# A change to a kernel

A Trainium2 kernel in raw Bass. Each change is traced through the code before it is run; then its result is given, and at the end why.

## The inputs

From the reference program:

~~~python
D_MODEL = 1024
BATCH = 1
SEQ = 512
DEPTH = 2
DEC_BATCH = 8
DEC_SEQ = 1
PAST_LEN = 4096
PAGE_SIZE = 128
N_ATT_LAYERS = (DEPTH + 1) // 2
N_CONV_LAYERS = DEPTH // 2
ATT_WIDTH = D_MODEL // 2
N_ATT_HEADS = 4
ATT_HD = ATT_WIDTH // (2 * N_ATT_HEADS)
Q_BLOCK = 128
N_BUCKETS = 32
MAX_DISTANCE = 128
RG_WIDTH = D_MODEL // 2
RG_BLOCKS = 8
RG_BD = RG_WIDTH // RG_BLOCKS
RG_CONV = 4
RG_C = 8.0
SC_WIDTH = D_MODEL
SC_CONV = 3
N_KEYS = 128
N_EXPERTS = N_KEYS * N_KEYS
PEER_HEADS = 8
PEER_KDIM = 256
PEER_TOPK = 16
PEER_BLOCK = 256
EPS = 1e-6
SPLIT_A = (ATT_WIDTH, 2 * ATT_WIDTH, 3 * ATT_WIDTH, 3 * ATT_WIDTH + RG_WIDTH)
IN_A_WIDTH = 3 * ATT_WIDTH + 2 * RG_WIDTH
kernel_name = "hybrid_diffattn_rglru_shortconv_peer_step"
~~~

The reference program's inputs, by name, type and shape:

~~~text
x_prompt: float32 [1, 512, 1024]
x_sample: float32 [8, 1, 1024]
cache_k: float32 [1, 320, 128, 4, 128]
cache_v: float32 [1, 320, 128, 4, 128]
page_table: int32 [8, 32]
state_rglru_h: float32 [1, 8, 512]
state_rglru_conv: float32 [1, 8, 3, 512]
state_sconv: float32 [1, 8, 2, 1024]
rel_bias: float32 [32, 4]
norm_mix: float32 [2, 1024]
norm_ffn: float32 [2, 1024]
norm_final: float32 [1024]
w_in_a: float32 [1, 1024, 2560]
w_out_a: float32 [1, 1024, 1024]
lambda_q1: float32 [1, 64]
lambda_k1: float32 [1, 64]
lambda_q2: float32 [1, 64]
lambda_k2: float32 [1, 64]
subln_g: float32 [1, 128]
rg_conv_w: float32 [1, 4, 512]
rg_conv_b: float32 [1, 512]
rg_wa: float32 [1, 8, 64, 64]
rg_ba: float32 [1, 512]
rg_wi: float32 [1, 8, 64, 64]
rg_bi: float32 [1, 512]
rg_lambda: float32 [1, 512]
w_in_c: float32 [1, 1024, 3072]
sc_conv_w: float32 [1, 3, 1024]
w_out_c: float32 [1, 1024, 1024]
peer_wq: float32 [2, 1024, 2048]
peer_keys: float32 [2, 8, 2, 128, 128]
peer_u: float32 [2, 16384, 1024]
peer_v: float32 [2, 16384, 1024]
~~~

## The kernel

This version passes the check below. Parts that the changes do not touch are left out, as marked.

~~~python
import math
from contextlib import ExitStack
import concourse.bass as bass
import numpy as np
from concourse import mybir
F32 = mybir.dt.float32
I32 = mybir.dt.int32
U32 = mybir.dt.uint32
ALU = mybir.AluOpType
ACT = mybir.ActivationFunctionType
AX = mybir.AxisListType
P = 128
D = 1024
KD = D // P
SEQ = 512
TILES = SEQ // P
DEC = 8
TOK = SEQ + DEC
HALF = TOK // 2
HEADS = 4
HD = 64
# ... lines 22 to 29 left out
PH = 8
TOPK = 16
NKEY = 128
NEXP = NKEY * NKEY
HC = 2 * PH
SEL = PH * TOPK
EPS = 1e-6
# ... lines 37 to 39 left out
BLK = 512
PG = 4
PSLOTS = 4
# ... lines 43 to 48 stand in the diff
    exact = BUCKETS // 2
    n = np.maximum(dist, 0)
    nf = np.maximum(n, 1).astype(np.float32)
# ... lines 52 to 54 left out
def shape_constants():
# ... lines 56 to 68 left out
    ident = np.eye(P, dtype=np.float32)
    sel = np.zeros((DEC, DEC, P), np.float32)
    for i in range(DEC):
# ... lines 72 to 78 stand in the diff
    return {"c_oh": oh, "c_ohd": ohd, "c_ident": ident, "c_sel": sel, "c_rep": rep, "c_small": small}
class Chain:
    def __init__(self, eng, sem):
        self.eng, self.sem, self.n = eng, sem, 0
    def __call__(self, ins):
        self.n += 1
        ins.then_inc(self.sem, 1)
        self.eng.wait_ge(self.sem, self.n)
    def clear(self):
        self.eng.sem_clear(self.sem)
        self.n = 0
def wait_apart(eng, go, sem, value):
    eng.wait_ge(sem, value)
    eng.sem_inc(go, 1)
def rows(t):
    return P if t < TILES else DEC
def cols(t):
    return slice(t * P, t * P + rows(t))
# ... lines 97 to 99 left out
def program(nc, ins, outs, ctx):
    def sb(name, shape, dt=F32):
        return ctx.enter_context(nc.sbuf_tensor(name, shape, dt))
    def sem(name):
        return ctx.enter_context(nc.semaphore(name))
# ... lines 105 to 124 stand in the diff
        assert off + n <= AREA, (off, shape)
        v = area[:, off:off + n]
        if len(shape) == 2:
            v = v.rearrange("p (a b) -> p a b", a=shape[0])
        elif len(shape) == 3:
# ... lines 130 to 135 stand in the diff
    xp = at(11776, RB, SEQ + RGC - 1)
    xd = at(13836, RB, DEC, RGC)
    grT = at(13964, RB, TOK)
# ... lines 139 to 166 left out
    cgT = at(0, KD, TOK)
    cxp = at(4160, KD, SEQ + SCC - 1)
# ... lines 169 to 205 stand in the diff
    xland = sem("xland")
    gland = sem("gland")
    gused = sem("gused")
    normed = sem("normed")
    dve_s, act_s, pool_s = sem("dve_s"), sem("act_s"), sem("pool_s")
    wland = [sem("wland0"), sem("wland1")]
    wused = sem("wused")
    aready, afree = sem("aready"), sem("afree")
    vready, vfree = sem("vready"), sem("vfree")
    stored = sem("stored")
    mixin = sem("mixin")
    rgst = sem("rgst")
    tpost = sem("tpost")
# ... lines 219 to 225 left out
    acts = sem("acts")
    scored = sem("scored")
# ... lines 228 to 235 stand in the diff
    geld = sem("geld")
    decs = sem("decs")
    repd = sem("repd")
    peerd = sem("peerd")
    sconst = sem("sconst")
    meansq, rstd, dnorm = sem("meansq"), sem("rstd"), sem("dnorm")
    headq, headd = sem("headq"), sem("headd")
# ... lines 243 to 254 stand in the diff
        for c, v in (("c_ident", ident[:, :]), ("c_sel", selb[:, :, :]), ("c_rep", rep[:, :]),
                     ("c_small", small[:, :]), ("prm", prm[:, :])):
            sp.dma_start(v, ins[c]).then_inc(consts, 16)
        for i, n in enumerate(("lambda_q1", "lambda_k1", "lambda_q2", "lambda_k2")):
            sp.dma_start(lamv[:, i, :], ins[n].broadcast_to([P, HD])).then_inc(consts, 16)
        sp.dma_start(h0s[:, :, :], ins["h0"]).then_inc(hland, 16)
        sp.dma_start(xd[:, :, :, 0:RGC - 1], ins["rgbuf"]).then_inc(hland, 16)
        x3 = ins["x_prompt"].rearrange("(t p) d -> p t d", p=P)
        sp.dma_start(xs[:, 0:TILES, :], x3).then_inc(xland, 16)
        sp.dma_start(xs[0:DEC, TILES, :], ins["x_sample"]).then_inc(xland, 16)
        nblk = [0]
        def weight(k=1):
            for _ in range(k):
                n = nblk[0]
                name, j = W_ORDER[n]
                if n >= 2:
                    sp.wait_ge(wused, n - 1)
                sp.dma_start(wr[:, n % 2, :, :], ins[name][j]).then_inc(wland[n % 2], 16)
                nblk[0] += 1
        weight(5)
        def page_loop(cache, g0):
            with sp.Fori(0, DEC) as b:
                for g in range(PAGES // PG):
                    wait_apart(sp, go, kfree, b * (PAGES // PG) + (g0 + g + 1))
                    for i in range(PG):
                        page = sp.value_load(ins["page_table"][0:1, bass.ds(b * PAGES + g * PG + i, 1)],
                                             min_val=0, max_val=NPHYS - 1)
                        sp.dma_start(pages[:, g % PSLOTS, i, :],
                                     cache[bass.ds(page * P, P), :]).then_inc(kland[g % PSLOTS], 16)
        page_loop(ins["cache_k"], 0)
        page_loop(ins["cache_v"], DEC * (PAGES // PG))
        for h in range(HEADS):
            sp.wait_ge(toepl, h + 1)
            sp.dma_start(ins["skew"][h], wide).then_inc(stored, 16)
            n_stores[0] += 1
            sp.wait_ge(stored, 16 * n_stores[0])
            n = SEQ + P - 1
            src = bass.AP(ins["skew"].tensor, h * P * n + P - 1, [[n - 1, P], [1, SEQ]])
# ... lines 293 to 302 stand in the diff
            sp.wait_ge(normed, 4 * (TILES + 1) + t + 1)
            dst = y3[:, t, :] if t < TILES else outs["y_sample"]
            sp.dma_start(dst, hn[0:rows(t), t, :]).then_inc(stored, 16)
            n_stores[0] += 1
        sp.wait_ge(stored, 16 * (n_stores[0]))
        sp.wait_ge(sconst, 16 * 10)
    @block.gpsimd
# ... lines 310 to 343 stand in the diff
        def abank():
            g = na[0]
            na[0] += 1
            if g >= 4:
                pe.wait_ge(afree, g - 3)
            return ps[g % 4]
        def vbank():
            g = nv[0]
            nv[0] += 1
            if g >= 4:
                pe.wait_ge(vfree, g - 3)
            return ps[4 + g % 4]
# ... lines 356 to 370 left out
        def natural(bank_of, ready, lhs):
# ... lines 372 to 377 left out
            pe.wait_ge(ready, (na if bank_of is abank else nv)[0])
            pe.sem_inc(wused, 1)
        def tlayout(bank_of, ready, counter):
            w = wblock()
            for c in range(BLK // P):
                for half in range(2):
                    b = bank_of()
                    for k in range(KD):
                        m = pe.matmul(b[:, 0:HALF], w[:, k, c * P:(c + 1) * P], hT[:, k, half * HALF:(half + 1) * HALF],
                                      start=(k == 0), stop=(k == KD - 1))
                    m.then_inc(ready, 1)
            pe.wait_ge(ready, counter[0])
# ... lines 390 to 395 stand in the diff
            natural(abank, aready, hT)
        for _ in range(2):
            tlayout(abank, aready, na)
        pe.wait_ge(afree, na[0])
        for t in range(TILES):
            for part in range(2):
# ... lines 402 to 405 left out
                m.then_inc(aready, 1)
        for b_ in range(DEC):
            b = abank()
            pe.matmul(b[:, :], selb[:, b_, :], z[0:DEC, TILES, 0:AW], start=True, stop=True).then_inc(aready, 1)
# ... lines 410 to 452 left out
        for h in range(HEADS):
# ... lines 454 to 473 left out
            pe.matmul(b[:, :], ones[:, :], sq, start=True, stop=True).then_inc(vready, 1)
        pe.wait_ge(rgst, 1)
        pe.wait_ge(sconst, 16 * 8)
        for m_ in range(2):
            for c in range(RB):
                for half in range(2):
                    b = abank()
                    pe.matmul(b[:, 0:HALF], wab[:, m_, c, :], xc[:, c, half * HALF:(half + 1) * HALF],
                              start=True, stop=True).then_inc(aready, 1)
        pe.wait_ge(mixin, 5)
        for _ in range(2):
            natural(vbank, vready, cat)
# ... lines 486 to 520 stand in the diff
        pe.wait_ge(afree, na[0])
        for _ in range(2):
            tlayout(abank, aready, na)
        for _ in range(2):
            tlayout(vbank, vready, nv)
        for _ in range(2):
            tlayout(abank, aready, na)
        pe.wait_ge(mixin, 6)
        for _ in range(2):
# ... lines 530 to 532 left out
    def _(act):
        na = [0]
        step = Chain(act, act_s)
        def take():
            g = na[0]
            na[0] += 1
            act.wait_ge(aready, g + 1)
            return ps[g % 4]
# ... lines 541 to 544 left out
        def t_out(norm):
            roots(norm)
            for t in range(TILES + 1):
                r = rows(t)
                for k0 in range(0, KD, 4):
                    b = take()
# ... lines 551 to 556 stand in the diff
        t_out(0)
        act.wait_ge(normed, TILES + 1)
        act.wait_ge(aready, na[0])
        for j in range(3):
            for t in range(TILES + 1):
                b = take()
                act.copy(z[0:rows(t), t, j * AW:(j + 1) * AW], b[0:rows(t), :]).then_inc(afree, 1)
        for j in range(2):
            for c in range(RB):
                b = take()
                if j == 0:
                    act.copy(xp[:, c, RGC - 1:RGC - 1 + HALF], b[:, 0:HALF]).then_inc(afree, 1)
                else:
                    act.copy(grT[:, c, 0:HALF], b[:, 0:HALF]).then_inc(afree, 1)
# ... lines 571 to 586 left out
        for t in range(TILES):
            for part in range(2):
                b = take()
                dst = (qT if part == 0 else kT)[:, :, cols(t)]
                src = b[:, :].rearrange("p (h c) -> p h c", h=HEADS)
# ... lines 592 to 645 left out
        for m_, dst in enumerate((gr_, gi_)):
            for c in range(RB):
                for half in range(2):
                    b = take()
                    o = PRM["ba" if m_ == 0 else "bi"] + c
                    act.activation(dst[:, c, half * HALF:(half + 1) * HALF], b[:, 0:HALF], ACT.Sigmoid,
                                   bias=prm[:, o:o + 1]).then_inc(afree, 1)
        act.wait_ge(afree, na[0])
# ... lines 654 to 656 left out
        act.activation(gg[:, :, :], grT[:, :, :], ACT.Gelu_apprx_tanh).then_inc(asm_, 1)
        act.wait_ge(headq, HEADS + 1)
        act.activation(gr_[:, :, :], gr_[:, :, :], ACT.Sqrt, scale=4.0).then_inc(headd, 1)
        act.wait_ge(rgst, 3)
        act.dma_start(outs["hs"], hs[:, :, SEQ - 1:TOK]).then_inc(tpost, 16)
        act.dma_start(outs["rgp"], xp[:, :, SEQ:SEQ + RGC - 1]).then_inc(tpost, 16)
        act.dma_start(outs["rgs"], xd[:, :, :, 1:RGC]).then_inc(tpost, 16)
        act.wait_ge(tpost, 16 * 7)
        def peer(l, norm):
# ... lines 666 to 698 stand in the diff
        next_gain(1)
# ... lines 700 to 702 left out
        act.wait_ge(afree, na[0])
        act.dma_start(cxd[:, :, :, 0:SCC - 1], ins["sbuf0"]).then_inc(sconst, 16)
        for dst in (cgT, None, bgT):
# ... lines 706 to 722 left out
    def _(dve):
        step = Chain(dve, dve_s)
        nv, nn = [0], [0]
        def take():
            g = nv[0]
            nv[0] += 1
            dve.wait_ge(vready, g + 1)
            return ps[4 + g % 4]
        def norm():
            n = nn[0]
            nn[0] += 1
# ... lines 734 to 740 stand in the diff
            step(dve.reciprocal(st[:, 40:40 + TILES + 1], st[:, 40:40 + TILES + 1]))
# ... lines 742 to 747 left out
        def add_out():
            for j in range(2):
                for t in range(TILES + 1):
# ... lines 751 to 753 left out
                    dve.tensor_tensor(x, x, b[0:r, :], ALU.add).then_inc(vfree, 1)
            dve.wait_ge(vfree, nv[0])
# ... lines 756 to 767 stand in the diff
        dve.wait_ge(sconst, 16 * 3)
# ... lines 769 to 779 left out
        dve.wait_ge(afree, A_QB)
# ... lines 781 to 901 left out
        dve.wait_ge(headd, HEADS + 1)
# ... lines 903 to 909 left out
        step(dve.tensor_tensor(hs[:, :, SEQ:TOK], hs[:, :, SEQ:TOK], u[:, :, SEQ:TOK], ALU.add))
        dve.sem_inc(rgst, 1)
# ... lines 912 to 918 stand in the diff
                step(dve.max_index(i16[0:r, hc, 0:8], v16[0:r, hc, 0:8], row))
                step(dve.match_replace(two, v16[0:r, hc, 0:8], row, LOW))
                step(dve.max(v16[0:r, hc, 8:16], two))
                step(dve.max_index(i16[0:r, hc, 8:16], v16[0:r, hc, 8:16], two))
            dve.sem_inc(scfree, 1)
            step(dve.tensor_copy(i16f[0:r, :, :], i16[0:r, :, :]))
            for h in range(PH):
                step(dve.tensor_tensor(cand[0:r, h, :].rearrange("p (a b) -> p a b", a=TOPK),
                                       v16[0:r, 2 * h, :].unsqueeze(2).broadcast_to([r, TOPK, TOPK]),
                                       v16[0:r, 2 * h + 1, :].unsqueeze(1).broadcast_to([r, TOPK, TOPK]), ALU.add))
                row, two, c = cand[0:r, h, :], sc2[0:r, :], c16[0:r, h * TOPK:(h + 1) * TOPK]
                step(dve.max(s16[0:r, h, 0:8], row))
                step(dve.max_index(c[:, 0:8], s16[0:r, h, 0:8], row))
                step(dve.match_replace(two, s16[0:r, h, 0:8], row, LOW))
                step(dve.max(s16[0:r, h, 8:16], two))
                step(dve.max_index(c[:, 8:16], s16[0:r, h, 8:16], two))
            step(dve.tensor_copy(gsum[0:r, :], s16[0:r, :, 0]))
            step(dve.tensor_tensor(s16[0:r, :, :], s16[0:r, :, :], gsum[0:r, :].unsqueeze(2).broadcast_to([r, PH, TOPK]),
                                   ALU.subtract))
            dve.sem_inc(dexs, 1)
            step(dve.tensor_scalar(chi[0:r, :], c16[0:r, :], 4, None, ALU.logical_shift_right))
# ... lines 940 to 972 stand in the diff
            b = take()
            step(dve.tensor_tensor(dsel.rearrange("p a h k -> p (a h) k"), b[:, 0:2 * SEL].rearrange("p (a k) -> p a k", k=TOPK),
                                   small[:, 16:32].unsqueeze(1).broadcast_to([P, 2 * PH, TOPK]), ALU.mult))
# ... lines 976 to 1013 stand in the diff
            dve.sem_inc(decs, 1)
            for c in range(2):
                b = take()
# ... lines 1017 to 1022 stand in the diff
        dve.wait_ge(afree, A_CG)
        for k in range(KD):
            b = take()
            dve.tensor_tensor(cxp[:, k, SCC - 1:SCC - 1 + HALF], b[:, 0:HALF], cgT[:, k, 0:HALF], ALU.mult)\
                .then_inc(vfree, 1)
            b = take()
            step(dve.tensor_tensor(cxp[:, k, SCC - 1 + HALF:SCC - 1 + SEQ], b[:, 0:SEQ - HALF], cgT[:, k, HALF:SEQ], ALU.mult))
            dve.tensor_tensor(cxd[:, k, :, SCC - 1], b[:, SEQ - HALF:HALF], cgT[:, k, SEQ:TOK], ALU.mult)\
                .then_inc(vfree, 1)
        dve.wait_ge(vfree, nv[0])
        dve.wait_ge(sconst, 16 * 9)
# ... lines 1034 to 1046 left out
def blocks(w, first=0, n=None):
# ... lines 1048 to 1061 left out
def kernel(**a):
# ... lines 1063 to 1086 left out
    prm[:, 33:] = chan(a["sc_conv_w"][0], KD).reshape(P, -1)
    f["prm"] = prm
# ... lines 1089 to 1094 stand in the diff
    nc = bacc.Bacc("TRN2", target_bir_lowering=False, num_devices=1)
    arrays, ins, outs = {}, {}, {}
    for name, v in f.items():
        v = np.ascontiguousarray(v)
        arrays[name + "_in"] = v
        ins[name] = nc.dram_tensor(name + "_in", v.shape, mybir.dt.from_np(v.dtype), kind="ExternalInput").ap()
    ins["skew"] = nc.dram_tensor("skew", [HEADS, P, SEQ + P - 1], F32).ap()
    for name, shape in OUTS.items():
        outs[name] = nc.dram_tensor(name, shape, F32, kind="ExternalOutput").ap()
# ... lines 1104 to 1115 left out
~~~

## The check

Each version is built for the chip and then run in the instruction-level simulator with its race detector on. The run must end, and the outputs must be finite and agree with the reference within bounds. A version can fail by a data race, a semaphore race, a deadlock, NaN or inf, wrong values, a read of memory that it has not written, or a refusal by the build. The simulator fills memory that was never written with NaN and refuses most reads of bytes that still belong to an earlier tile.

## Change 1, to the kernel above

~~~diff
--- before.py
+++ after.py
@@ -43,6 +43,14 @@
 GSLOTS = 8
 GBODY = 2 * GSLOTS
 LAST = SEL // GBODY
+GRP = 4
+DT = 2
+GT = TILES - DT
+NCH = NEXP // P
+RANGES = 4
+CH = NCH // RANGES
+CB = 4
+OT = DT * P // CH
 PRM = dict(conv_w=0, conv_b=16, ba=20, bi=24, lam=28, subln=32, sconv=33)
 NPRM = 33 + KD * SCC
 def bucket(dist):
@@ -72,7 +80,8 @@
         sel[i, i] = 1.0
     part = np.arange(P)
     rep = (part[None, :] // TOPK == np.arange(DEC)[:, None]).astype(np.float32)
-    small = np.zeros((P, 16 + 16 + DEC), np.float32)
+    small = np.zeros((P, 16 + 16 + DEC + P), np.float32)
+    small[:, 40:40 + P] = np.arange(P)
     small[:, 0:16] = np.arange(16)
     small[:, 16:32] = part[:, None] % TOPK == np.arange(16)[None, :]
     small[:, 32:32 + DEC] = part[:, None] // TOPK == np.arange(DEC)[None, :]
@@ -105,20 +114,17 @@
     xs = sb("xs", [P, TILES + 1, D])
     hn = sb("hn", [P, TILES + 1, D])
     hT = sb("hT", [P, KD, TOK])
-    wr = sb("wr", [P, 2, KD, BLK])
     gain = sb("gain", [P, D])
-    junk = sb("junk", [P, D])
     ident = sb("ident", [P, P])
     ones = sb("ones", [P, P])
-    selb = sb("selb", [DEC, DEC, P])
     rep = sb("rep", [DEC, P])
-    small = sb("small", [P, 16 + 16 + DEC])
+    small = sb("small", [P, 16 + 16 + DEC + P])
+    io128 = small[:, 40:40 + P]
     prm = sb("prm", [P, NPRM])
-    lamv = sb("lamv", [P, 4, HD])
     h0s = sb("h0s", [P, RB, DEC])
     st = sb("st", [P, 64])
     kq = sb("kq", [P, 160])
-    AREA = 26400
+    AREA = 36860
     area = sb("area", [P, AREA])
     def at(off, *shape):
         n = math.prod(shape)
@@ -130,6 +136,9 @@
             v = v.rearrange("p (a b c) -> p a b c", a=shape[0], b=shape[1])
         return v
     cat = hT
+    wr = area[:, 26400:26400 + 2 * KD * BLK].rearrange("p (s k c) -> p s k c", s=2, k=KD)
+    lamv = at(24000, 4, HD)
+    selb = area[0:DEC, 34600:34600 + DEC * P].rearrange("p (b c) -> p b c", b=DEC)
     z = at(0, TILES + 1, 3 * AW)
     qT = at(7680, HEADS, SEQ)
     kT = at(9728, HEADS, SEQ)
@@ -169,37 +178,47 @@
     cxd = at(8272, KD, DEC, SCC)
     bgT = at(8464, KD, TOK)
     cvT = at(12624, KD, TOK)
-    pq = at(0, HC, TOK)
-    keys = at(8320, HC, NKEY)
-    sc = at(10368, HC, NKEY)
-    sc2 = at(12416, 256)
-    v16 = at(12672, HC, TOPK)
-    i16 = area[:, 12928:13184].bitcast(U32).rearrange("p (a b) -> p a b", a=HC)
-    i16f = at(13184, HC, TOPK)
-    cand = at(13440, PH, 256)
-    s16 = at(15488, PH, TOPK)
-    c16 = area[:, 15616:15744].bitcast(U32)
-    chi = area[:, 15744:15872].bitcast(U32)
-    clo = area[:, 15872:16000].bitcast(U32)
-    hif = at(16000, SEL)
-    lof = at(16128, SEL)
-    e1f = at(16256, SEL)
-    e2f = at(16384, 2, SEL)
-    gsum = at(16640, PH)
-    eix = area[:, 16768:16768 + TILES * SEL].bitcast(I32).rearrange("p (a b) -> p a b", a=TILES)
-    gt = at(17280, TILES, SEL)
-    dots = at(17792, SEL)
-    coef = at(17920, SEL)
-    d16 = at(18048, GBODY)
-    ixs = area[:, 18064:18064 + 2 * GSLOTS].bitcast(I32)
-    ring = at(18080, GSLOTS, D)
-    xrep = at(10368, D)
-    dsel = at(11400, 2, PH, TOPK)
-    dex = at(11660, 2 * PH)
-    dix = area[:, 11680:11688].bitcast(I32)
-    ddot = at(11690, PH)
-    dcf = at(11700, PH)
-    dw = at(11720, PH, DEC)
+    wqs = [at(j * KD * BLK, KD, BLK) for j in range(4)]
+    keys = at(16384, HC, NKEY)
+    pq = at(18432, 2, HC, P)
+    sc = at(22528, HC, NKEY)
+    sc2 = at(24576, 256)
+    v16 = at(24832, HC, TOPK)
+    i16 = area[:, 25088:25344].bitcast(U32).rearrange("p (a b) -> p a b", a=HC)
+    i16f = at(25344, HC, TOPK)
+    cand = at(25600, PH, 256)
+    s16 = at(27648, PH, TOPK)
+    c16 = area[:, 27776:27904].bitcast(U32)
+    chi = area[:, 27904:28032].bitcast(U32)
+    clo = area[:, 28032:28160].bitcast(U32)
+    hif = at(28160, SEL)
+    lof = at(28288, SEL)
+    e1f = at(28416, SEL)
+    e2f = at(28544, 2, SEL)
+    e2s = at(28808, SEL)
+    gsum = at(28800, PH)
+    dsel = at(25600, 2, PH, TOPK)
+    eT = at(29000, 3, DT * P)
+    eix = area[:, 29768:29768 + GT * SEL].bitcast(I32).rearrange("p (a b) -> p a b", a=GT)
+    gt = at(30024, GT, SEL)
+    dots = at(30280, SEL)
+    coef = at(30408, SEL)
+    d16 = at(30536, GBODY)
+    ixs = area[:, 30552:30568].bitcast(I32)
+    dex = at(30568, 2 * PH)
+    dix = area[:, 30584:30592].bitcast(I32)
+    ddot = at(30592, PH)
+    dcf = at(30600, PH)
+    dw = at(30608, PH, DEC)
+    G = [at(i * CH * DT * P, CH, DT * P) for i in range(2)]
+    us = [at(16384 + i * D, KD, P) for i in range(4)]
+    vs = [at(20480 + i * D, D) for i in range(2)]
+    e2oh = [at(22528 + i * OT * P, OT, P) for i in range(2)]
+    e1oh = [at(24576 + i * OT * CH, OT, CH) for i in range(2)]
+    ga = at(25088, 2, DT * P)
+    cT = at(25600, 2, DT * P)
+    ring = [at(30700 + i * D, D) for i in range(6)] + [at(26112 + i * D, D) for i in range(2)]
+    xrep = at(16384, D)
     ps = [ctx.enter_context(nc.psum_tensor(f"ps{i}", [P, 512], F32)) for i in range(8)]
     go = sem("go")
     consts = sem("consts")
@@ -228,8 +247,21 @@
     scfree = sem("scfree")
     chosen = sem("chosen")
     expd = sem("expd")
-    rland = [sem(f"rland{i}") for i in range(GSLOTS)]
+    rland = [sem(f"rland{i}") for i in range(2)]
     rfree = sem("rfree")
+    wqland = sem("wqland")
+    efree = sem("efree")
+    uland = [sem(f"uland{i}") for i in range(4)]
+    vland = [sem(f"vland{i}") for i in range(2)]
+    uready = sem("uready")
+    gelud = sem("gelud")
+    mulr = sem("mulr")
+    vdn = sem("vdn")
+    oready = sem("oready")
+    gready = sem("gready")
+    gevac = sem("gevac")
+    ydone, yfree = sem("ydone"), sem("yfree")
+    peerover = sem("peerover")
     dexs = sem("dexs")
     keyl = sem("keyl")
     dotd = sem("dotd")
@@ -243,12 +275,12 @@
     lamq, lamd, hland = sem("lamq"), sem("lamd"), sem("hland")
     block = ctx.enter_context(nc.Block())
     W_ORDER = [("w_in_a", j) for j in range(5)] + [("w_out_a", j) for j in range(2)] + \
-              [("wq0", j) for j in range(4)] + [("w_in_c", j) for j in (2, 3, 4, 5, 0, 1)] + \
-              [("w_out_c", j) for j in range(2)] + [("wq1", j) for j in range(4)]
+              [("w_in_c", j) for j in (2, 3, 4, 5, 0, 1)] + [("w_out_c", j) for j in range(2)]
     A_QB = 2 * (TILES + 1) + 3 * (TILES + 1) + 2 * 2 * RB + 2 * TILES + DEC + 1
-    A_PEER = 2 * (TILES + 1) + 2 * HC + 4 * (TILES + 1) + 2
+    A_PEER = 2 * (TILES + 1) + HC // 4 * (TILES + 1) * 2 + DT + 2
     A_CG = A_QB + 2 * HEADS + 2 * HEADS * TILES + 4 * RB + A_PEER + 2 * (TILES + 1) + 2 * KD
     A_BG = A_CG + 2 * KD
+    GROUPS = GT * 2 * SEL // GRP + 2 * PH // GRP
     n_stores = [0]
     @block.sync
     def _(sp):
@@ -293,10 +325,26 @@
             sp.dma_start(bias[:, h, :], src).then_inc(pt_, 16)
             sp.wait_ge(pt_, 16 * (h + 1))
         weight(2)
-        weight(4)
+        def tables(l):
+            sp.wait_ge(mixin, 5 + l)
+            sp.wait_ge(tpost, 16 * (7 + l))
+            sp.wait_ge(sconst, 16 * (8 + 2 * l))
+            for j in range(4):
+                sp.dma_start(wqs[j], ins[f"wq{l}"][j]).then_inc(wqland, 16)
+            sp.wait_ge(chosen, (l + 1) * (TILES + 2))
+            with sp.Fori(0, NCH // CB) as j:
+                for c in range(CB):
+                    wait_apart(sp, go, uready, j * CB + (l * NCH + c + 1))
+                    sp.dma_start(us[c], ins[f"peer_ut{l}"][bass.ds(j * (CB * P) + c * P, P), :, :])\
+                        .then_inc(uland[c], 16)
+                    wait_apart(sp, go, vdn, j * CB + (l * NCH + c + 1))
+                    sp.dma_start(vs[c % 2], ins[f"peer_v{l}"][bass.ds(j * (CB * P) + c * P, P), :])\
+                        .then_inc(vland[c % 2], 16)
+        tables(0)
+        sp.wait_ge(peerover, 1)
         weight(6)
         weight(2)
-        weight(4)
+        tables(1)
         assert nblk[0] == len(W_ORDER)
         y3 = outs["y_prompt"].rearrange("(t p) d -> p t d", p=P)
         for t in range(TILES + 1):
@@ -310,34 +358,33 @@
     def _(pool):
         pool.memset(ones[:, :], 1.0).then_inc(go, 1)
         pool.wait_ge(go, 1)
+        def group(l, what, idx, half):
+            for i in range(GRP):
+                r = half * GRP + i
+                pool.indirect_dma_start(ring[r], None, ins[what + str(l)],
+                                        bass.IndirectOffsetOnAxis(ap=idx[:, i:i + 1], axis=0)).then_inc(rland[half], 16)
         def gathers(l, what, tile_ix, g0):
-            tab = ins[what + str(l)]
             with pool.Fori(0, LAST) as i:
                 pool.sem_clear(pool_s)
+                for n in range(GBODY // GRP):
+                    if n % 2 == 0:
+                        o = n // 2 * GSLOTS
+                        pool.tensor_copy(ixs[:, o:o + GSLOTS], tile_ix[:, bass.ds(i * GBODY + o, GSLOTS)])\
+                            .then_inc(pool_s, 1)
+                    wait_apart(pool, go, rfree, i * (GBODY // GRP) + (g0 + n + 1))
+                    pool.wait_ge(pool_s, n // 2 + 1)
+                    group(l, what, ixs[:, n * GRP:(n + 1) * GRP], n % 2)
+        for l in range(2):
+            base = l * GROUPS
+            pool.wait_ge(chosen, (l + 1) * (TILES + 2))
+            for t in range(GT):
+                gathers(l, "peer_u", eix[:, t, :], base + t * 2 * SEL // GRP)
+                gathers(l, "peer_v", eix[:, t, :], base + (t * 2 + 1) * SEL // GRP)
+            g0 = base + GT * 2 * SEL // GRP
+            for n, what in enumerate(("peer_u", "peer_v")):
                 for half in range(2):
-                    o = half * GSLOTS
-                    pool.tensor_copy(ixs[:, o:o + GSLOTS], tile_ix[:, bass.ds(i * GBODY + o, GSLOTS)])\
-                        .then_inc(pool_s, 1)
-                    for r in range(GSLOTS):
-                        wait_apart(pool, go, rfree, i * GBODY + (g0 + o + r + 1))
-                        pool.wait_ge(pool_s, half + 1)
-                        pool.indirect_dma_start(ring[:, r, :], None, tab,
-                                                bass.IndirectOffsetOnAxis(ap=ixs[:, o + r:o + r + 1], axis=0))\
-                            .then_inc(rland[r], 16)
-        for l in range(2):
-            base = l * (TILES * 2 * SEL + 2 * PH)
-            for t in range(TILES):
-                pool.wait_ge(chosen, l * (TILES + 2) + t + 1)
-                gathers(l, "peer_u", eix[:, t, :], base + t * 2 * SEL)
-                gathers(l, "peer_v", eix[:, t, :], base + t * 2 * SEL + SEL)
-            g0 = base + TILES * 2 * SEL
-            pool.wait_ge(chosen, l * (TILES + 2) + TILES + 2)
-            for n, what in enumerate(("peer_u", "peer_v")):
-                for h in range(PH):
-                    pool.wait_ge(rfree, g0 + n * PH + h + 1)
-                    pool.indirect_dma_start(ring[:, h, :], None, ins[what + str(l)],
-                                            bass.IndirectOffsetOnAxis(ap=dix[:, h:h + 1], axis=0))\
-                        .then_inc(rland[h], 16)
+                    pool.wait_ge(rfree, g0 + 2 * n + half + 1)
+                    group(l, what, dix[:, half * GRP:(half + 1) * GRP], half)
     @block.tensor
     def _(pe):
         na, nv, nb = [0], [0], [0]
@@ -390,6 +437,9 @@
             pe.sem_inc(wused, 1)
         pe.wait_ge(consts, 16 * 9)
         pe.wait_ge(go, 1)
+        pe.sem_inc(uready, 4)
+        pe.sem_inc(vdn, 2)
+        pe.sem_inc(gready, 2)
         transposes(0)
         pe.wait_ge(afree, na[0])
         for _ in range(3):
@@ -486,35 +536,106 @@
         def peer(l, norm):
             transposes(norm)
             pe.wait_ge(afree, na[0])
-            for _ in range(4):
-                tlayout(abank, aready, na)
-            pe.wait_ge(afree, na[0])
+            pe.wait_ge(wqland, 64 * (l + 1))
             pe.wait_ge(keyl, 16 * (l + 1))
-            for t in range(TILES + 1):
+            def queries(t):
                 for g in range(HC // 4):
                     b = abank()
                     for c in range(4):
-                        hc = 4 * g + c
-                        m = pe.matmul(b[0:rows(t), c * P:(c + 1) * P], pq[:, hc, cols(t)], keys[:, hc, :],
-                                      start=True, stop=True)
+                        for k in range(KD):
+                            m = pe.matmul(b[:, c * P:c * P + rows(t)], wqs[g][:, k, c * P:(c + 1) * P], hT[:, k, cols(t)],
+                                          start=(k == 0), stop=(k == KD - 1))
                     m.then_inc(aready, 1)
+                return na[0]
+            def scores(t, got):
+                pe.wait_ge(afree, got)
+                for g in range(HC // 4):
+                    b = abank()
+                    for c in range(4):
+                        m = pe.matmul(b[0:rows(t), c * P:(c + 1) * P], pq[:, t % 2, 4 * g + c, 0:rows(t)],
+                                      keys[:, 4 * g + c, :], start=True, stop=True)
+                    m.then_inc(aready, 1)
+            def turn(t):
+                pe.wait_ge(chosen, l * (TILES + 2) + t + 1)
+                b = abank()
+                for i, v in enumerate((e1f, e2s, coef)):
+                    m = pe.transpose(b[:, i * P:(i + 1) * P], v, ident[:, :])
+                m.then_inc(aready, 1)
+            q = [queries(0), queries(1)]
+            scores(0, q[0])
+            q.append(queries(2))
+            scores(1, q[1])
+            turn(0)
+            q.append(queries(3))
+            scores(2, q[2])
+            turn(1)
+            q.append(queries(4))
+            scores(3, q[3])
+            scores(4, q[4])
             pe.wait_ge(chosen, l * (TILES + 2) + TILES + 1)
+            b = vbank()
+            pe.matmul(b[:, 0:2 * SEL], rep[:, :], e2f[0:DEC, :, :], start=True, stop=True).then_inc(vready, 1)
+            pe.wait_ge(vfree, nv[0])
+            pe.wait_ge(afree, na[0])
+            pe.wait_ge(chosen, (l + 1) * (TILES + 2))
+            for i in range(4):
+                pe.matmul(ps[2 + i][:, :], ones[:, :], cT[:, :, :], start=True, stop=False, skip_group_check=True)
+            def first(n, c):
+                wait_apart(pe, go, gelud, n + 1)
+                wait_apart(pe, go, uland[c], (n - c) * 4 + 16)
+                for k in range(KD):
+                    m = pe.matmul(ps[c % 2][:, 0:DT * P], us[c][:, k, :], hT[:, k, 0:DT * P],
+                                  start=(k == 0), stop=(k == KD - 1))
+                m.then_inc(uready, 1)
+            def second(n, c):
+                wait_apart(pe, go, mulr, n + 3)
+                wait_apart(pe, go, vland[c % 2], (n - c) * 8 + 16 * (c // 2 + 1))
+                for t in range(DT):
+                    for h in range(2):
+                        m = pe.matmul(ps[2 + 2 * t + h][:, :], cT[:, c % 2, t * P:(t + 1) * P],
+                                      vs[c % 2][:, h * 512:(h + 1) * 512], start=False, stop=False, skip_group_check=True)
+                m.then_inc(vdn, 1)
+            def gates(n, c):
+                wait_apart(pe, go, oready, n + 1)
+                wait_apart(pe, go, gevac, n + 1)
+                for i in range(OT):
+                    m = pe.matmul(ps[6 + c % 2][:, i * CH:(i + 1) * CH], e2oh[c % 2][:, i, :], e1oh[c % 2][:, i, :],
+                                  start=True, stop=True)
+                m.then_inc(gready, 1)
+            with pe.Fori(0, CH // CB) as j:
+                for c in range(CB):
+                    gates(j * CB + (l * NCH + c), c)
+            first(l * NCH, 0)
+            def chunks(j, r, more=True):
+                for c in range(CB):
+                    n = j * CB + (l * NCH + r * CH + c)
+                    if more or c < CB - 1:
+                        first(n + 1, (c + 1) % CB)
+                    if r < RANGES - 1:
+                        gates(n + CH, c)
+                    second(n, c)
+            for r in range(RANGES):
+                with pe.Fori(0, CH // CB - (r == RANGES - 1)) as j:
+                    chunks(j, r)
+            chunks(CH // CB - 1, RANGES - 1, more=False)
+            pe.wait_ge(vdn, (l + 1) * NCH + 2)
+            pe.sem_inc(ydone, 1)
+            pe.wait_ge(yfree, l + 1)
             for c in range(2):
                 b = abank()
                 pe.matmul(b[:, :], rep[:, :], hn[0:DEC, TILES, c * 512:(c + 1) * 512], start=True, stop=True)\
                     .then_inc(aready, 1)
-            b = vbank()
-            pe.matmul(b[:, 0:2 * SEL], rep[:, :], e2f[0:DEC, :, :], start=True, stop=True).then_inc(vready, 1)
             pe.wait_ge(decs, l + 1)
             b0, b1 = vbank(), vbank()
             for h in range(PH):
-                use = (l + 1) * (TILES * 2 * SEL // GSLOTS + 2)
-                pe.wait_ge(rland[h], 16 * use)
+                if h % GRP == 0:
+                    pe.wait_ge(rland[h // GRP], 64 * (l + 1) * (GROUPS // 2))
                 for c, b in enumerate((b0, b1)):
-                    m = pe.matmul(b[0:DEC, :], dw[:, h, :], ring[:, h, c * 512:(c + 1) * 512],
+                    m = pe.matmul(b[0:DEC, :], dw[:, h, :], ring[h][:, c * 512:(c + 1) * 512],
                                   start=(h == 0), stop=(h == PH - 1))
-                m.then_inc(rfree, 1)
-            pe.wait_ge(rfree, (l + 1) * (TILES * 2 * SEL + 2 * PH) + GSLOTS)
+                if h % GRP == GRP - 1:
+                    m.then_inc(rfree, 1)
+            pe.wait_ge(rfree, (l + 1) * GROUPS + 2)
             pe.sem_inc(vready, 2)
         peer(0, 1)
         transposes(2)
@@ -551,6 +672,8 @@
                     act.copy(hT[:, k0:k0 + 4, cols(t)],
                              b[:, :].rearrange("p (k c) -> p k c", k=4)[:, :, 0:r]).then_inc(afree, 1)
         act.dma_start(gain[:, :], ins["gain0"].broadcast_to([P, D])).then_inc(gland, 16)
+        act.sem_inc(gelud, 2)
+        act.sem_inc(gevac, 2)
         act.wait_ge(lamq, 1)
         step(act.activation(st[:, 8:10], st[:, 8:10], ACT.Exp))
         act.activation(st[:, 24:28], st[:, 24:28], ACT.Exp).then_inc(lamd, 1)
@@ -666,33 +789,77 @@
             act.wait_ge(mixin, 5 + l)
             act.dma_start(keys[:, :, :], ins[f"keys{l}"]).then_inc(keyl, 16)
             t_out(norm)
-            for j in range(4):
-                for c in range(BLK // P):
-                    for half in range(2):
-                        b = take()
-                        act.copy(pq[:, j * 4 + c, half * HALF:(half + 1) * HALF], b[:, 0:HALF]).then_inc(afree, 1)
-            for t in range(TILES + 1):
+            def queries(t):
+                for g in range(HC // 4):
+                    b = take()
+                    act.copy(pq[:, t % 2, 4 * g:4 * g + 4, 0:rows(t)],
+                             b[:, :].rearrange("p (a c) -> p a c", a=4)[:, :, 0:rows(t)]).then_inc(afree, 1)
+            def scores(t):
                 if l * (TILES + 1) + t:
                     act.wait_ge(scfree, l * (TILES + 1) + t)
                 for g in range(HC // 4):
                     b = take()
-                    m = act.copy(sc[0:rows(t), 4 * g:4 * g + 4, :],
-                                 b[0:rows(t), :].rearrange("p (a c) -> p a c", a=4))
-                    m.then_inc(afree, 1)
+                    act.copy(sc[0:rows(t), 4 * g:4 * g + 4, :],
+                             b[0:rows(t), :].rearrange("p (a c) -> p a c", a=4)).then_inc(afree, 1)
                 act.wait_ge(afree, na[0])
                 act.sem_inc(peerd, 1)
+            def exps(t):
                 act.wait_ge(dexs, l * (TILES + 1) + t + 1)
                 act.activation(s16[0:rows(t), :, :], s16[0:rows(t), :, :], ACT.Exp).then_inc(geld, 1)
-            act.wait_ge(scfree, (l + 1) * (TILES + 1))
+            def turn(t):
+                b = take()
+                step(act.copy(eT[:, :, t * P:(t + 1) * P], b[:, 0:3 * P].rearrange("p (a c) -> p a c", a=3)))
+                act.sem_inc(afree, 1)
+                act.sem_inc(efree, 1)
+            queries(0)
+            queries(1)
+            scores(0)
+            queries(2)
+            exps(0)
+            scores(1)
+            turn(0)
+            queries(3)
+            exps(1)
+            scores(2)
+            turn(1)
+            queries(4)
+            exps(2)
+            scores(3)
+            exps(3)
+            scores(4)
+            exps(4)
+            def gelu(n, c):
+                wait_apart(act, go, uready, n + 5)
+                wait_apart(act, go, mulr, n + 1)
+                act.activation(ga[:, c % 2, :], ps[c % 2][:, 0:DT * P], ACT.Gelu_apprx_tanh).then_inc(gelud, 1)
+            def gates(n, c, tok):
+                wait_apart(act, go, gready, n + 3)
+                r = (n0[0] // CH) % 2
+                act.copy(G[r][:, :, bass.ds(tok, OT)],
+                         ps[6 + c % 2][:, 0:OT * CH].rearrange("p (t e) -> p e t", t=OT)).then_inc(gevac, 1)
+            n0 = [0]
+            with act.Fori(0, CH // CB) as j:
+                for c in range(CB):
+                    gates(j * CB + (l * NCH + c), c, j * (CB * OT) + c * OT)
+            for r in range(RANGES):
+                n0[0] = (r + 1) * CH
+                with act.Fori(0, CH // CB) as j:
+                    for c in range(CB):
+                        n = j * CB + (l * NCH + r * CH + c)
+                        gelu(n, c)
+                        if r < RANGES - 1:
+                            gates(n + CH, c, j * (CB * OT) + c * OT)
+                if r % 2 == 0:
+                    act.wait_ge(dotd, l * (GT + 1) + r // 2 + 1)
+                    act.activation(dots[:, :], dots[:, :], ACT.Gelu_apprx_tanh).then_inc(acts, 1)
+            act.wait_ge(yfree, l + 1)
             for c in range(2):
                 b = take()
                 act.copy(xrep[:, c * 512:(c + 1) * 512], b[:, :]).then_inc(afree, 1)
             act.wait_ge(afree, na[0])
             act.sem_inc(repd, 1)
-            for t in range(TILES + 1):
-                act.wait_ge(dotd, l * (TILES + 1) + t + 1)
-                src = dots[:, :] if t < TILES else ddot[:, :]
-                act.activation(src, src, ACT.Gelu_apprx_tanh).then_inc(acts, 1)
+            act.wait_ge(dotd, (l + 1) * (GT + 1))
+            act.activation(ddot[:, :], ddot[:, :], ACT.Gelu_apprx_tanh).then_inc(acts, 1)
         def next_gain(n):
             act.wait_ge(gused, n)
             act.dma_start(gain[:, :], ins[f"gain{n}"].broadcast_to([P, D])).then_inc(gland, 16)
@@ -734,7 +901,7 @@
             dve.wait_ge(gland, 16 * (n + 1))
             for t in range(TILES + 1):
                 r = rows(t)
-                step(dve.tensor_tensor_reduce(junk[0:r, :], xs[0:r, t, :], xs[0:r, t, :], 1.0 / D, EPS,
+                step(dve.tensor_tensor_reduce(hn[0:r, t, :], xs[0:r, t, :], xs[0:r, t, :], 1.0 / D, EPS,
                                               ALU.mult, ALU.add, st[0:r, 40 + t:41 + t]))
             dve.sem_inc(meansq, 1)
             dve.wait_ge(rstd, n + 1)
@@ -756,12 +923,14 @@
         step(dve.memset(st[:, :], 1.0))
         dve.wait_ge(consts, 16 * 9)
         for i in range(2):
-            step(dve.tensor_tensor_reduce(junk[:, 0:HD], lamv[:, 2 * i, :], lamv[:, 2 * i + 1, :], 1.0, 0.0,
+            step(dve.tensor_tensor_reduce(lamv[:, 2 * i, :], lamv[:, 2 * i, :], lamv[:, 2 * i + 1, :], 1.0, 0.0,
                                           ALU.mult, ALU.add, st[:, 8 + i:9 + i]))
         lam_ = prm[:, PRM["lam"]:PRM["lam"] + RB]
         step(dve.scalar_tensor_tensor(st[:, 24:28], lam_, -1.0, lam_, ALU.mult, ALU.min))
         dve.sem_inc(lamq, 1)
-        dve.sem_inc(rfree, GSLOTS)
+        dve.sem_inc(rfree, 2)
+        dve.sem_inc(mulr, 2)
+        dve.sem_inc(efree, 1)
         dve.wait_ge(xland, 32)
         norm()
         step(dve.memset(xp[:, :, 0:RGC - 1], 0.0))
@@ -912,7 +1081,7 @@
         step(dve.tensor_tensor(cat[:, HEADS:HEADS + RB, :], hs, gg, ALU.mult))
         dve.sem_inc(mixin, 1)
         add_out()
-        def choose(r):
+        def choose(r, wait_places):
             for hc in range(HC):
                 row, two = sc[0:r, hc, :], sc2[0:r, 0:NKEY]
                 step(dve.max(v16[0:r, hc, 0:8], row))
@@ -940,33 +1109,60 @@
             step(dve.tensor_scalar(clo[0:r, :], c16[0:r, :], 15, None, ALU.bitwise_and))
             step(dve.tensor_copy(hif[0:r, :], chi[0:r, :]))
             step(dve.tensor_copy(lof[0:r, :], clo[0:r, :]))
+            wait_places()
             big = cand[0:r, :, :].rearrange("p h (k j) -> p h k j", j=TOPK)
             flat = cand[0:r, :, :].rearrange("p h (k j) -> p (h k) j", j=TOPK)
-            for half, (pos, dst) in enumerate(((hif, e1f[0:r, :]), (lof, e2f[0:r, 0, :]))):
+            for half, (pos, dst) in enumerate(((hif, e1f[0:r, :]), (lof, e2s[0:r, :]))):
                 step(dve.tensor_tensor(flat, pos[0:r, :].unsqueeze(2).broadcast_to([r, SEL, TOPK]),
                                        small[0:r, 0:16].unsqueeze(1).broadcast_to([r, SEL, TOPK]), ALU.is_equal))
                 idx = i16f[0:r, :, :].rearrange("p (h c) j -> p h c j", c=2)[:, :, half, :]
                 step(dve.tensor_tensor(big, big, idx.unsqueeze(2).broadcast_to([r, PH, TOPK, TOPK]), ALU.mult))
                 step(dve.tensor_reduce(dst, flat, AX.X, ALU.add))
-            step(dve.scalar_tensor_tensor(e2f[0:r, 0, :], e1f[0:r, :], float(NKEY), e2f[0:r, 0, :], ALU.mult, ALU.add))
+            step(dve.scalar_tensor_tensor(e2f[0:r, 0, :], e1f[0:r, :], float(NKEY), e2s[0:r, :], ALU.mult, ALU.add))
         def gates(r, dst):
             step(dve.tensor_reduce(gsum[0:r, :], s16[0:r, :, :], AX.X, ALU.add))
             step(dve.reciprocal(gsum[0:r, :], gsum[0:r, :]))
             step(dve.tensor_tensor(dst, s16[0:r, :, :], gsum[0:r, :].unsqueeze(2).broadcast_to([r, PH, TOPK]), ALU.mult))
+        def onehots(n, c, r, tok):
+            wait_apart(dve, go, gready, n + 1)
+            iota = io128[:, r * CH:(r + 1) * CH].unsqueeze(1).broadcast_to([P, OT, CH])
+            k = step.n + 1
+            dve.tensor_tensor(e1oh[c % 2], iota, eT[:, 0, bass.ds(tok, OT)].unsqueeze(2).broadcast_to([P, OT, CH]),
+                              ALU.is_equal).then_inc(dve_s, 1)
+            dve.tensor_tensor(e2oh[c % 2], io128[:, :].unsqueeze(1).broadcast_to([P, OT, P]),
+                              eT[:, 1, bass.ds(tok, OT)].unsqueeze(2).broadcast_to([P, OT, P]), ALU.is_equal)\
+                .then_inc(dve_s, 1)
+            step.n += 2
+            dve.wait_ge(dve_s, k)
+            dve.tensor_tensor(e1oh[c % 2], e1oh[c % 2],
+                              eT[:, 2, bass.ds(tok, OT)].unsqueeze(2).broadcast_to([P, OT, CH]), ALU.mult)\
+                .then_inc(dve_s, 1)
+            step.n += 1
+            dve.wait_ge(dve_s, step.n)
+            dve.sem_inc(oready, 1)
         def peer(l):
             norm()
-            with dve.Fori(0, TILES) as t:
+            per = TILES + 2
+            with dve.Fori(0, DT) as t:
                 step.clear()
                 wait_apart(dve, go, peerd, t + (l * (TILES + 1) + 1))
-                choose(P)
+                choose(P, lambda: wait_apart(dve, go, efree, t + (l * DT + 1)))
                 wait_apart(dve, go, geld, t + (l * (TILES + 1) + 1))
+                gates(P, coef.rearrange("p (h k) -> p h k", h=PH))
+                dve.sem_inc(chosen, 1)
+            dve.wait_ge(efree, (l + 1) * DT + 1)
+            with dve.Fori(0, GT) as t:
+                step.clear()
+                wait_apart(dve, go, peerd, t + (l * (TILES + 1) + DT + 1))
+                choose(P, lambda: None)
+                wait_apart(dve, go, geld, t + (l * (TILES + 1) + DT + 1))
                 gates(P, coef.rearrange("p (h k) -> p h k", h=PH))
                 step(dve.tensor_copy(gt[:, bass.ds(t, 1), :].rearrange("p a c -> p (a c)"), coef))
                 step(dve.tensor_copy(eix[:, bass.ds(t, 1), :].rearrange("p a c -> p (a c)"), e2f[:, 0, :]))
                 dve.sem_inc(chosen, 1)
             step.clear()
             dve.wait_ge(peerd, (l + 1) * (TILES + 1))
-            choose(DEC)
+            choose(DEC, lambda: None)
             dve.wait_ge(geld, (l + 1) * (TILES + 1))
             gates(DEC, e2f[0:DEC, 1, :].rearrange("p (h k) -> p h k", h=PH))
             dve.sem_inc(chosen, 1)
@@ -976,38 +1172,73 @@
             dve.sem_inc(vfree, 1)
             step(dve.tensor_reduce(dex, dsel.rearrange("p a h k -> p (a h) k"), AX.X, ALU.add))
             step(dve.tensor_copy(dix[:, :], dex[:, 0:PH]))
+            step(dve.memset(cT[:, :, :], 0.0))
             dve.sem_inc(chosen, 1)
-            use0 = l * (TILES * 2 * SEL // GSLOTS + 2)
-            for t in range(TILES):
-                with dve.Fori(0, LAST) as i:
+            with dve.Fori(0, CH // CB) as j:
+                step.clear()
+                for c in range(CB):
+                    onehots(j * CB + (l * NCH + c), c, 0, j * (CB * OT) + c * OT)
+            for r in range(RANGES):
+                t, values = DT + r // 2, r % 2 == 1
+                acc = (xs[:, t, :], hn[:, t, :])
+                if values:
+                    dve.wait_ge(acts, HEADS + l * (GT + 1) + r // 2 + 1)
+                    step(dve.tensor_tensor(coef[:, :], dots[:, :], gt[:, r // 2, :], ALU.mult))
+                    step(dve.memset(acc[1], 0.0))
+                dve.wait_ge(gevac, l * NCH + (r + 1) * CH + 2)
+                with dve.Fori(0, CH // CB) as j:
                     step.clear()
-                    for r in range(GBODY):
-                        wait_apart(dve, go, rland[r % GSLOTS], i * 32 + 16 * (use0 + t * 32 + r // GSLOTS + 1))
-                        step(dve.tensor_tensor_reduce(junk[:, :], ring[:, r % GSLOTS, :], hn[:, t, :], 1.0, 0.0,
-                                                      ALU.mult, ALU.add, d16[:, r:r + 1]))
+                    if values:
+                        step(dve.tensor_copy(d16[:, :], coef[:, bass.ds(j * GBODY, GBODY)]))
+                    for c in range(CB):
+                        n = j * CB + (l * NCH + r * CH + c)
+                        wait_apart(dve, go, gelud, n + 3)
+                        wait_apart(dve, go, vdn, n + 1)
+                        dve.tensor_tensor(cT[:, c % 2, :], ga[:, c % 2, :],
+                                          G[r % 2][:, bass.ds(j * CB + c, 1), :].rearrange("p a t -> p (a t)"), ALU.mult)\
+                            .then_inc(mulr, 1)
+                        if r < RANGES - 1:
+                            onehots(n + CH, c, r + 1, j * (CB * OT) + c * OT)
+                        half = c % 2
+                        base = l * (GROUPS // 2) + r * (SEL // GSLOTS)
+                        wait_apart(dve, go, rland[half], j * 128 + 64 * (base + c // 2 + 1))
+                        for i in range(GRP):
+                            row, q = ring[half * GRP + i], c * GRP + i
+                            if not values:
+                                m = dve.tensor_tensor_reduce(row, row, hn[:, t, :], 1.0, 0.0, ALU.mult, ALU.add,
+                                                             d16[:, q:q + 1])
+                                if i < GRP - 1:
+                                    m.then_inc(dve_s, 1)
+                                    step.n += 1
+                                else:
+                                    step(m)
+                            else:
+                                step(dve.scalar_tensor_tensor(acc[i % 2], row, d16[:, q:q + 1], acc[i % 2],
+                                                              ALU.mult, ALU.add))
                         dve.sem_inc(rfree, 1)
-                    step(dve.tensor_copy(dots[:, bass.ds(i * GBODY, GBODY)], d16[:, :]))
+                    if not values:
+                        step(dve.tensor_copy(dots[:, bass.ds(j * GBODY, GBODY)], d16[:, :]))
                 step.clear()
-                dve.sem_inc(dotd, 1)
-                dve.wait_ge(acts, HEADS + l * (TILES + 1) + t + 1)
-                step(dve.tensor_tensor(coef[:, :], dots[:, :], gt[:, t, :], ALU.mult))
-                with dve.Fori(0, LAST) as i:
-                    step.clear()
-                    step(dve.tensor_copy(d16[:, :], coef[:, bass.ds(i * GBODY, GBODY)]))
-                    for r in range(GBODY):
-                        wait_apart(dve, go, rland[r % GSLOTS], i * 32 + 16 * (use0 + t * 32 + 16 + r // GSLOTS + 1))
-                        step(dve.scalar_tensor_tensor(xs[:, t, :], ring[:, r % GSLOTS, :], d16[:, r:r + 1], xs[:, t, :],
-                                                      ALU.mult, ALU.add))
-                        dve.sem_inc(rfree, 1)
-                step.clear()
+                if values:
+                    step(dve.tensor_tensor(acc[0], acc[0], acc[1], ALU.add))
+                else:
+                    dve.sem_inc(dotd, 1)
+            dve.wait_ge(ydone, l + 1)
+            for t in range(DT):
+                for h in range(2):
+                    x = xs[:, t, h * 512:(h + 1) * 512]
+                    step(dve.tensor_tensor(x, x, ps[2 + 2 * t + h][:, :], ALU.add))
+            dve.sem_inc(yfree, 1)
             dve.wait_ge(repd, l + 1)
             for h in range(PH):
-                dve.wait_ge(rland[h], 16 * (use0 + TILES * 32 + 1))
-                step(dve.tensor_tensor_reduce(junk[:, :], ring[:, h, :], xrep, 1.0, 0.0, ALU.mult, ALU.add,
+                if h % GRP == 0:
+                    dve.wait_ge(rland[h // GRP], 64 * ((l + 1) * (GROUPS // 2) - 1))
+                step(dve.tensor_tensor_reduce(ring[h], ring[h], xrep, 1.0, 0.0, ALU.mult, ALU.add,
                                               ddot[:, h:h + 1]))
-                dve.sem_inc(rfree, 1)
+                if h % GRP == GRP - 1:
+                    dve.sem_inc(rfree, 1)
             dve.sem_inc(dotd, 1)
-            dve.wait_ge(acts, HEADS + (l + 1) * (TILES + 1))
+            dve.wait_ge(acts, HEADS + (l + 1) * (GT + 1))
             step(dve.tensor_tensor(dcf, ddot, dex[:, PH:2 * PH], ALU.mult))
             step(dve.tensor_tensor(dw, small[:, 32:32 + DEC].unsqueeze(1).broadcast_to([P, PH, DEC]),
                                    dcf.unsqueeze(2).broadcast_to([P, PH, DEC]), ALU.mult))
@@ -1017,6 +1248,7 @@
                 x = xs[0:DEC, TILES, c * 512:(c + 1) * 512]
                 dve.tensor_tensor(x, x, b[0:DEC, :], ALU.add).then_inc(vfree, 1)
             dve.wait_ge(vfree, nv[0])
+            dve.sem_inc(peerover, 1)
         peer(0)
         norm()
         step(dve.memset(cxp[:, :, 0:SCC - 1], 0.0))
@@ -1089,6 +1321,7 @@
     for l in range(2):
         f[f"keys{l}"] = a["peer_keys"][l].transpose(3, 0, 1, 2).reshape(P, HC, NKEY)
         f[f"peer_u{l}"] = a["peer_u"][l]
+        f[f"peer_ut{l}"] = a["peer_u"][l].reshape(NCH, P, KD, P).transpose(0, 3, 2, 1).reshape(NCH * P, KD, P)
         f[f"peer_v{l}"] = a["peer_v"][l]
     f.update(shape_constants())
     f["c_mask"] = np.full((1, HEADS), MASK, np.float32)
~~~

### Trace

1. Hunks in order.
- Constants: CH=32, CB=4, OT=2·128/32=8, GRP=4, DT=GT=2, NCH=128.
- `small` widens to 168 columns, with `io128` at 40.
- `wr`, `lamv`, `selb` move into `area` (36860 words); `junk` goes.
- New peer layout: `wqs`, `G`, `us`, `vs`, one-hots, `ga`, `cT`, an eight-row ring.
- New semaphores; W_ORDER loses wq; A_PEER is recounted.
- SP gets `tables`; Pool gathers groups of four.
- PE gets queries/scores/turn, then first/second/gates. ACT and DVE get the matching loops.
- `norm` and the lambda products write into their own operands' space; `peer_ut` is added.

2. Space, bytes per partition: area 147440, xs 20480, hn 20480, hT 16640, gain 4096, ident+ones+rep 1536, small 672, prm 57·4=228, h0s 128, st 256, kq 640. The sum is 212596; rounding to 32 gives 212640. The Trainium skill gives about 208 KiB usable, 212992. It fits by 352.

3. Overlaps in `area`. `wr` is 26400..34592, `selb` 34600..35624, ring rows 0-5 30700..36844, rows 6-7 26112..28160. Small peer names end at dw 30672, below 30700; gsum 28800..28808, e2s 28808..28936 and eT 29000..29768 are disjoint. Ring rows 6-7 cover cand, s16, c16, chi, clo, but Pool waits `chosen, (l + 1) * (TILES + 2)`, after the last choose. `us`/`vs` over keys and pq wait the same count in SP. `cT` over dsel is memset after the stepped reduce of dsel.

4. Does `lamv` at 24000 meet a page load? The SP issues pages after `weight(5)`, whose n=4 waits `wused` 3. That needs projections evacuated by ACT, and ACT waits `lamq` first. DVE raises lamq after reading lamv. Where pages lie is left out; this order covers it.

5. `wqs` over 0..16384. SP waits mixin 5, tpost 16·7 and sconst 16·8. The printed `mixin` increment follows the stepped cat product, and tpost 7 covers the three state stores. For layer 1 it waits mixin 6, tpost 8, sconst 10; the lines that raise those are left out. `weight(6)` overwrites peer space only after `peerover`, raised after PE consumed the ring and vfree came back.

6. Bank order in the selection part. PE issues q0,q1,s0,q2,s1,t0,q3,s2,t1,q4,s3,s4; ACT takes the same order. The count is 10+20+20+2+2=54, equal to A_PEER 10+40+2+2. pq has two slots: ACT writes queries(2) after taking all scores(0) banks, so PE has read slot 0. `scores` waits `afree, got` before reading pq.

7. Can `turn` and DVE block each other? choose(0) needs efree 1 (preloaded); choose(1) needs 2, from turn(0). ACT does scores(1), turn(0), queries(3), then exps(1). DVE raises dexs before `wait_places()`. The GT loop starts after efree 3. Layer 1, t=0 needs 3, already there. No cycle; coef, e1f and e2s are safe from overwrite.

8. Expert chunks, n=0: first waits gelud 1 (preload 2) and uland 16. Gelu waits uready 5=4+1 and mulr 1. The multiply waits gelud 3, vdn 1. second waits mulr 3 and vland 16. At n=6, c=2: uland (4)·4+16=32, vland[0] 32+32=64, the fourth load of slot 0. At n=127: vland[1] 124·8+32=1024, matching 64 loads. SP's uready n+1 means first(n−4) finished, vdn n+1 means second(n−2) finished. PE's last range is seven trips plus a tail without a 129th first.

9. Gates: DVE gready n+1 means gates(n−2) read the one-hots; PE oready n+1, gevac n+1 frees ps[6+c%2]; ACT gready n+3. Each range makes 32, 128 per layer.

10. Does ACT overwrite G while DVE reads it? In range r, gates(n+32) writes G[(r+1)%2], read in range r−1. At n=32r, gelu's mulr n+1 only proves multiply n−2, so multiply 32r−1 looks open. But PE issues second(32r−1), which waits `mulr` 32r+2, before gates(32r+32); ACT waits for that gates' gready. Closed. The forward direction closes with DVE's `gevac, l * NCH + (r + 1) * CH + 2`.

11. Circular wait in this loop? gates(n+32) on PE needs onehots(n+32), which DVE issues after multiply n. Multiply n needs gelu(n) and second(n−2), both issued ahead. first(n+1) needs gelu(n−1) and u(n+1); SP issues that after v(n), needing second(n−2). ACT stops after range 0 for dotd, which DVE raises after its range; DVE waits acts afterwards. All progress.

12. PSUM: the zero matmul starts ps[2..5] with cT=0 of 512 columns after vfree, afree and chosen are full. DVE's first write of cT follows first(0)'s gelu, and matmuls complete in order. second accumulates with start=False; no other start touches those banks. DVE reads them after ydone; PE returns to abank after yfree. Gelu reads ps[0..1], gates ps[6..7], so banks stay apart.

13. Gathers: 132 groups per layer, 66 per half. Group k waits rfree k+1 with preload 2. DVE waits 64·(l·66+16r+2j+c//2+1). `ixs[0:8]` is rewritten after group 4i+3 was issued, which proved 4i+1 freed; `ixs[8:16]` similarly. Decode uses 66−1 for u, 66 for v; PE's waits sit behind decs.

14. DVE steps: onehots waits k with e2oh's increment queued behind, but the engine is a strict FIFO, and `step.n` is waited in full before each clear. The three unstepped dot products write distinct rows and d16 columns, and the fourth's step waits for their total. hn[:, t] becomes an accumulator only in the range after its dot products.

15. Values: out[e2, e1] per token from e2oh as stationary; ACT rearranges to e,t. peer_ut is (chunk, d, k, e), matching `us[c][:, k, :]` with hT. Iota slice r·32 matches chunk numbers. acts counts 3 per layer on both sides.

16. Nothing printed fails. The riskiest access is ACT's reuse of G across ranges, closed by `wait_apart(pe, go, mulr, n + 3)` ahead of gates on PE. Remaining doubt lies in 352 spare bytes and left-out tpost/sconst lines. A pass is expected.

Verdict before the run: it passes the check (chance of passing: 77 in 100).

### Result

The version passed the check.

## Why change 1 passed

A near version was refused by the build:

~~~text
AssertionError: ran out of SBUF while allocating tensor area (dt.float32[128, 37050]); need 148200B, have 147648B (base=81696, top=229344)
  line 1337, in kernel: build(nc, ins, outs)
  line 108, in build: program(nc, ins, outs, ctx)
  line 128, in program: area = sb("area", [P, AREA])
  line 111, in sb: return ctx.enter_context(nc.sbuf_tensor(name, shape, dt))
~~~

From that version to this one:

~~~diff
--- before.py
+++ after.py
@@ -125,5 +125,5 @@
     st = sb("st", [P, 64])
     kq = sb("kq", [P, 160])
-    AREA = 37050
+    AREA = 36860
     area = sb("area", [P, AREA])
     def at(off, *shape):
~~~

The tightest place is SBUF space. The change grows `area` from 26400 to `AREA = 36860` words, 147440 bytes per partition. It pays by deleting `junk` and by moving `wr`, `lamv` and `selb` inside `area`.

The near version differs only in `AREA = 37050`, 148200 bytes. Its message gives 147648 bytes left, with base 81696 and top 229344, so it was 552 over. The passing size leaves 208. The deciding rule is the builder's allocation limit, taken from the message.

The smaller size still holds every view. The highest are the six lower ring rows, `at(30700 + i * D, D)`, ending at 36844, and `selb`, ending at 35624. The `assert off + n <= AREA` therefore holds with 16 words over.

Packing old names on shared bytes then rests on order. Pool waits `chosen, (l + 1) * (TILES + 2)` before filling ring rows over `cand` and `c16`. SP waits `peerover` before `weight(6)` overwrites the peer space. The near run tests neither order, since it stopped at allocation; the passing run covers them in the simulator only.

On a chip. No chip run of this version is shown, and a pass in the simulator leaves that open.

The trace in hindsight. The forecast was right. Step 2 decided it: the byte total showed `area` fitting, though barely.

Step 2 is false in "It fits by 352". The message puts `area` at base 81696 with top 229344, so 147648 bytes are available and 147440 are needed: 208 spare. Step 16 repeats it as "352 spare bytes". The sum of the tensors printed, 212596, stands; the message shows slightly less room than the 212992 taken from the skill page's approximate figure.

Step 1 is false in saying that `norm` writes into its own operands' space: the changed line puts the product in `hn` while both inputs are `xs`. Only the lambda products write over one of their inputs, in `lamv`.

Step 5 rested on left-out lines for layer 1's `mixin`, `tpost` and `sconst` increments, and on the left-out lines that raise the four counts of tpost 7 other than the three printed stores. The pass settles those doubts for the simulator, as it does the G reuse in step 10.

To carry over. When a change folds separate tensors into one nearly full SBUF area, add up the bytes of all tensors against the builder's real limit, allowing some hundreds of bytes below the nominal 208 KiB, and check that the last view ends inside the area.
